# A change to a kernel

A Trainium2 kernel in raw Bass. Each change is traced through the code before it is run; then its result is given, and at the end why.

## The inputs

From the reference program:

~~~python
D_MODEL = 1024
BATCH = 1
SEQ = 512
DEPTH = 1
DEC_BATCH = 1
DEC_SEQ = 1024
PAST_LEN = 128
RMS_EPS = 1e-6
ATT_HEADS = 4
ATT_QK_DIM = 64
ATT_V_DIM = 2 * ATT_QK_DIM
ATT_WIDTH = ATT_HEADS * ATT_V_DIM
ROPE_DIM = ATT_QK_DIM // 4
ROPE_THETA = 500000.0
Q_BLOCK = 128
SSM_HEADS = 8
SSM_HEAD_DIM = 64
SSM_WIDTH = SSM_HEADS * SSM_HEAD_DIM
SSM_GROUPS = 2
SSM_STATE = 128
CONV_WIDTH = 5
CHUNK = 128
DT_MIN = 0.001
DT_MAX = 0.1
MIX_WIDTH = ATT_WIDTH + SSM_WIDTH
Q_COLS = ATT_HEADS * 2 * ATT_QK_DIM
K_COLS = ATT_HEADS * 2 * ATT_QK_DIM
V_COLS = ATT_WIDTH
Z_COLS = SSM_WIDTH
XBC_COLS = SSM_WIDTH + 2 * SSM_GROUPS * SSM_STATE
DT_COLS = 2 * SSM_HEADS
IN_COLS = Q_COLS + K_COLS + V_COLS + Z_COLS + XBC_COLS + DT_COLS
IN_SPLITS = (Q_COLS, Q_COLS + K_COLS, Q_COLS + K_COLS + V_COLS,
             Q_COLS + K_COLS + V_COLS + Z_COLS,
             Q_COLS + K_COLS + V_COLS + Z_COLS + XBC_COLS)
N_EXPERTS = 16
EXPERT_FF = 1024
CAPACITY_FACTOR = 2
~~~

The reference program's inputs, by name, type and shape:

~~~text
x_prompt: float32 [1, 512, 1024]
x_sample: float32 [1, 1024, 1024]
norm1_g: float32 [1, 1024]
w_in: float32 [1, 1024, 3088]
lam_qk: float32 [1, 4, 64]
attn_sub_g: float32 [1, 128]
conv_w: float32 [1, 5, 1024]
conv_b: float32 [1, 1024]
dt_bias: float32 [1, 2, 8]
a_log: float32 [1, 2, 8]
d_skip: float32 [1, 8]
ssm_norm_g: float32 [1, 512]
w_out: float32 [1, 1024, 1024]
norm2_g: float32 [1, 1024]
w_router: float32 [1, 1024, 16]
w_gate: float32 [1, 16, 1024, 1024]
w_up: float32 [1, 16, 1024, 1024]
w_down: float32 [1, 16, 1024, 1024]
final_g: float32 [1024]
~~~

## The kernel

This version passes the check below. Parts that the changes do not touch are left out, as marked.

~~~python
from contextlib import ExitStack
import concourse.bass as bass
from concourse import mybir
ALU = mybir.AluOpType
ACT = mybir.ActivationFunctionType
AX = mybir.AxisListType
F32 = mybir.dt.float32
F32R = mybir.dt.float32r
BF16 = mybir.dt.bfloat16
U32 = mybir.dt.uint32
P = 128
D = 1024
KT = D // P
CW = 256
BLK = 512
# ... lines 16 to 27 left out
NT = 12
CONV_AT = (3, 5, 7, 9, 11, 13, 15, 17)
CHOOSE_AT = (0, 0, 1, 1, 2, 4, 6, 8, 10, 12, 16, 18, 19, 20, 21, 22)
FIRST_CHUNK = {0: 0, 1: 12, 2: 28}
# ... lines 32 to 43 left out
CST = {n: (i * P, i * P + P) for i, n in enumerate(("ident", "cum_f", "cum_b", "neg_f", "neg_b", "rot", "ones"))}
NCST = P * len(CST)
class Order:
    def __init__(self, engine, sem):
        self.engine, self.sem, self.n = engine, sem, 0
    def step(self, ins):
        self.n += 1
        ins.then_inc(self.sem, 1)
    def wait(self):
        self.engine.wait_ge(self.sem, self.n)
    def link(self, ins):
        self.step(ins)
        self.wait()
def hybrid_encoder(nc, x, w_in, w_out, w_moe, params, consts, rope, gains, y):
# ... lines 58 to 60 left out
    def at(name, kb, shape, dt=F32):
        return nc.alloc_sbuf_tensor_at(name, shape, dt, offset=base + int(kb * KB) // 32 * 32)
    def sem(name):
        return ctx.enter_context(nc.semaphore(name))
    with ctx:
        wraw = at("wraw", 0, [P, 2, KT * CW])
        whi = at("whi", 16, [P, 2, KT, CW], F32R)
        wlo = at("wlo", 32, [P, 2, KT, CW], F32R)
# ... lines 69 to 76 left out
        conv_acc = [at("conv_acc0", S0, [P, 1024]), at("conv_acc1", S0 + 16, [P, 1024])]
        cos_t = at("cos_t", S0 + 4, [P, BLK])
        sin_t = at("sin_t", S0 + 6, [P, BLK])
# ... lines 80 to 85 stand in the diff
                for s in range(2)]
        wgtT = at("wgtT", S0 + 16, [P, 2, 1024])
        oatt = at("oatt", S0, [P, 8, 512])
# ... lines 89 to 106 left out
        x0 = at("x0", S0, [P, 8, CW])
# ... lines 108 to 111 left out
        x2 = at("x2", 128, [P, 8, D])
        h2 = at("h2", S0, [P, 4, D])
        h2T = at("h2T", 84, [P, 2, KT, P])
        gain2 = at("gain2", 92, [P, D])
# ... lines 116 to 121 left out
        xe_s = at("xe_s", 48, [P, D])
        xe_p = at("xe_p", 52, [64, D])
        xe_h = at("xe_h", 52, [P, D // 2])
# ... lines 125 to 130 left out
        ye_s = at("ye_s", 88, [P, D])
        ye_p = at("ye_p", 92, [64, D])
        tp = at("tp", 96, [64, 2, 2 * CW])
        whi_x = at("whi_x", 128, [P, 2, KT, CW], F32R)
        wlo_x = at("wlo_x", 144, [P, 2, KT, CW], F32R)
        wraw_x = at("wraw_x", S0, [P, 2, KT * CW])
        old = (MOE_CHUNK % 2, 1 - MOE_CHUNK % 2)
        moe_raw = [wraw[:, old[0], :], wraw[:, old[1], :], wraw_x[:, 0, :], wraw_x[:, 1, :]]
# ... lines 139 to 142 left out
        fin = at("fin", 100, [P, 7, D])
        fix_p = at("fix_p", S0 + 20, [64, D])
        gain = at("gain", 184.5, [P, D])
        junk = at("junk", 188.5, [P, D], BF16)
# ... lines 147 to 150 left out
        small = at("small", o, [P, 8, NT])
# ... lines 152 to 181 left out
        mark2 = at("mark2", o + 4.7, [1, 16])
# ... lines 183 to 189 left out
        h2_dram = nc.dram_tensor("h2_scratch", (NT * P, D), F32).ap()
        h2_halves = h2_dram.rearrange("r (h d) -> (r h) d", h=2)
        acc_dram = nc.dram_tensor("acc_scratch", (NT * P, D), F32).ap()
# ... lines 193 to 198 left out
        ident = c("ident")
        fixed_in = sem("fixed_in")
        gain_in = sem("gain_in")
# ... lines 202 to 207 left out
        xin_in = [sem("xin_in0"), sem("xin_in1")]
# ... lines 209 to 242 left out
                                                            sem("h2_turned"), sem("h2T_out"))
        rows_out = [sem(f"rows_out{i}") for i in range(4)]
# ... lines 245 to 252 stand in the diff
        first_turn, first_hi, first_lo = sem("first_turn"), sem("first_hi"), sem("first_lo")
        tile_done, red_done, silu_done, hm_done = sem("tile_done"), sem("red_done"), sem("silu_done"), sem("hm_done")
# ... lines 255 to 263 left out
        block = ctx.enter_context(nc.Block())
        def place(b, m):
# ... lines 266 to 271 stand in the diff
            return {0: 0, 1: TPB, 2: 0}[b]
        def chunk_used(eng, g):
            if g < 0:
                return
            for s in (1, 0):
                if g >= FIRST_OUT_CHUNK[s] and (s == 1 or g < FIRST_CHUNK[2]):
                    nt = SEQS[s][1]
                    done = 4 * SEQS[0][1] if s else 0
                    eng.wait_ge(op_done, done + nt * (g - FIRST_OUT_CHUNK[s] + 1))
                    return
            b = max(b for b in range(3) if g >= FIRST_CHUNK[b])
            j = g - FIRST_CHUNK[b]
            eng.wait_ge(col_done, NM * b + (2 * j + 2 if j < NCH - 1 else NM))
# ... lines 285 to 309 left out
        def final_tile(n):
            if n < 11:
                return fin[:, n % 7, :]
            return moe_raw[0][:, 0:D]
# ... lines 314 to 317 left out
        def chunk_split(eng, e, j):
            eng.wait_ge(w_lo_done, e * ECH + MOE_CHUNK + j + 1)
# ... lines 320 to 324 left out
        def att_part(nt, jo, i):
            half = i % 2 if jo == 0 else 0
            return pb[out_banks(nt, jo, i)[0]][:, CW * half:CW * half + CW]
        def ssm_part(nt, jo, i, g):
            return pb[out_banks(nt, jo, i)[1]][:, CW * g:CW * g + CW]
# ... lines 330 to 349 left out
        def phase(eng, n, but=None):
            for s in (phase_act, phase_dve, phase_pool):
                if s is not but:
# ... lines 353 to 360 stand in the diff
                    sp.wait_ge(w_lo_done, g - 1)
                sp.dma_start(wraw[:, g % 2, :], src).then_inc(raw_in[g % 2], 16)
            def swap_rows(s, b, m):
                i = m % 2
                if m == 8 and b != 1:
                    sp.wait_ge(tmp_clear, s + 1)
                if m < 10 and b:
                    sp.wait_ge(z_out[i], 16 * 2 * b)
                if m >= 10:
                    sp.wait_ge(rot_out, NR * b + m - 9)
                sp.wait_ge(col_out, NM * b + m + 1)
                for r in (0, 64):
# ... lines 373 to 390 stand in the diff
                    if j == 2:
                        phase(sp, 7 * s + 3)
                        nt = SEQS[s][1]
                        for cc in range(nt):
                            k, ch = 8 * s + cc, nt - 1 - cc
                            if cc >= 2:
                                sp.wait_ge(z_used, k - 1)
                            sp.dma_start(zin[:, k % 2, :].rearrange("p (j l) -> p j l", j=4),
                                         z_dram[blocks[ch // TPB]][:, :, (ch % TPB) * P:(ch % TPB + 1) * P]
                                         ).then_inc(z_in[k % 2], 16)
                    load(FIRST_OUT_CHUNK[s] + j, w_out[j])
            load(MOE_CHUNK, w_moe[0])
            load(MOE_CHUNK + 1, w_moe[1])
            phase(sp, 13)
            for i in (2, 3):
                sp.dma_start(moe_raw[i], w_moe[i]).then_inc(moe_raw_in[i][0], 16)
            def load_moe(e, j):
                sp.wait_ge(w_lo_done, e * ECH + (MOE_CHUNK + j + 1))
                i = ECH * ((j + 4) // ECH) + moe_src[(j + 4) % ECH]
                sp.dma_start(moe_raw[j % 4], w_moe[bass.ds(e * ECH + i, 1), :, :].rearrange("a p n -> (a p) n")
                             ).then_inc(moe_raw_in[j % 4][0], 16)
            def load_final(n):
                if n == 7:
                    sp.wait_ge(y_out, 16 * 4)
                if n >= 6:
                    sp.wait_ge(fss, squared(n - 6))
                sp.dma_start(final_tile(n), acc_dram[final_rows(n), :]).then_inc(y_in[n % 6], 16)
            def store_final(n):
                sp.wait_ge(fy, n + 1)
                sp.dma_start(y[final_rows(n), :], final_tile(n)).then_inc(y_out, 16)
            with sp.Fori(0, LATE) as e:
                for j in range(ECH):
                    load_moe(e, j)
            for j in range(ECH):
                load_moe(LATE, j)
                if j == 5:
                    sp.wait_ge(scattered, LATE + 1)
# ... lines 428 to 430 left out
            for j in range(ECH - 4):
                chunk_split(sp, last, j)
                sp.dma_start(moe_raw[j % 4], w_moe[last * ECH + moe_src[j + 4]]).then_inc(moe_raw_in[j % 4][0], 16)
                if j < 4:
                    store_final(j)
                if j == 5:
                    sp.wait_ge(scattered, last + 1)
                if j >= 5:
                    load_final(j - 1)
            chunk_split(sp, last, 8)
            for n in range(7, NT):
                load_final(n)
            sp.wait_ge(fix_out, 16)
            for n in range(4, NT):
                store_final(n)
            sp.wait_ge(end_out, 32)
        @block.gpsimd
# ... lines 448 to 459 stand in the diff
                if s:
                    phase(pool, ph, phase_pool)
                for b in blocks:
# ... lines 463 to 471 stand in the diff
                        for t in (TPB, TPB + 1):
                            load_tile(t)
                    for at_, m in enumerate(ORDER):
                        if b == 0 and at_ in (10, 22):
                            load_tile(6 if at_ == 10 else 7)
# ... lines 477 to 513 left out
                for d in range(2):
                    own.step(pool.tensor_copy(
                        a_dir[:, d, 0:16 * nt].rearrange("p (t n) -> p t n", n=16)[:, :, 8 * d:8 * d + 8],
                        dts[:, 6, 0:16 * nt].rearrange("p (t n) -> p t n", n=16)[:, :, 8 * d:8 * d + 8]))
                own.step(pool.tensor_copy(ident_r[:, :], ident))
                own.step(pool.tensor_copy(neg_r[:, :], c("neg_b")))
# ... lines 520 to 573 left out
                pool.dma_start(gain2[:, :], gains[1]).then_inc(gain_in, 16)
# ... lines 575 to 635 left out
            pool.dma_start(gain[:, :], gains[2]).then_inc(gain_in, 16)
# ... lines 637 to 660 left out
        def _(act):
            own = Order(act, own_act)
            tables = []
            ended = []
            def split(g):
                act.wait_ge(raw_in[g % 2], 16 * (g // 2 + 1))
                chunk_used(act, g - 2)
# ... lines 668 to 675 stand in the diff
            def tokens_hi(t, parts=(0, 1)):
                toks = slice(t % TPB * P, t % TPB * P + P)
                for q in parts:
                    act.wait_ge(h_turned, 2 * t + q + 1)
                    act.activation(ht_hi[:, 4 * q:4 * q + 4, toks],
                                   turn_bank(t, q).rearrange("p (k n) -> p k n", k=4), ACT.Copy
                                   ).then_inc(ht_hi_done, 1)
            def end():
# ... lines 684 to 686 left out
                act.activation(mark[0:1, 4:5], mark[0:1, 5:6], ACT.Copy).then_inc(phase_act, 1)
            def use_table(function):
                tables.append(function)
                act.activation(mark2[0:1, len(tables):len(tables) + 1], mark2[0:1, 0:1], function)
            def squares(act, s, a):
                t0, nt = SEQS[s][0:2]
                h, i = (4 * a) // nt, (4 * a) % nt
                act.wait_ge(o_scaled, t0 + a + 1)
                if t0 + a:
# ... lines 696 to 709 stand in the diff
            first_split(slice(KT // 2, KT)).then_inc(w_hi_done, 1)
            tokens_hi(0)
            tokens_hi(1)
            rms(2)
            rms(3)
            for s, (t0, nt, blocks, cap) in enumerate(SEQS):
# ... lines 716 to 719 left out
                def k_hi(h, halves):
                    if h >= 2:
                        act.wait_ge(sc_done, 2 * (4 * t0 + nt * (h - 1)))
                    for c_ in halves:
                        act.activation(khl[64 * c_:64 * c_ + 64, h % 2, c_, 0:L], kT[64 * c_:64 * c_ + 64, h, 0:L], ACT.Copy
                                       ).then_inc(khi_done, 1)
                def q_hi(a, pieces):
# ... lines 727 to 729 left out
                    for c_, half in pieces:
                        act.activation(qhl[64 * half:64 * half + 64, a % 2, c_, :],
                                       qT[64 * c_:64 * c_ + 64, h, i * P:i * P + BLK], ACT.Copy
                                       ).then_inc(qhi_done, 1)
                for b in blocks:
                    if b == 0:
# ... lines 736 to 745 stand in the diff
                    else:
                        tokens_hi(10)
                        tokens_hi(11)
                    for at_, m in enumerate(ORDER):
                        n = place(b, m)
                        if at_ % 2 == 0 and at_ < 24:
                            split(FIRST_CHUNK[b] + at_ // 2 + 1)
# ... lines 753 to 757 left out
                        if b == 0 and at_ == 2:
                            act.wait_ge(dt_in, 16)
                            act.activation(w_dt[:, :, 0:16], w_dt_raw[:, :, :], ACT.Copy).then_inc(dt_hi_done, 1)
# ... lines 761 to 777 left out
                        if m < 8:
                            ins = act.activation(xbc[:, m, 2 + tok:2 + tok + BLK], src, ACT.Copy)
                        elif m == DT:
                            r = NR * b + 12
                            act.wait_ge(rot_out, r - 1)
                            ins = act.activation(stage[0:32, r % 2, :], src[0:32, :], ACT.Copy)
                        elif m < 20:
# ... lines 785 to 787 left out
                            ins = act.activation(stage[:, r % 2, :], src, ACT.Copy, scale=0.125 if m < 12 else 1.0)
# ... lines 789 to 803 left out
                for u in range(4 * nt + 2):
                    U = 4 * t0 + u
                    if u < 4 * nt:
                        sl = prob[s][u % 2]
                        for c_ in range(2):
# ... lines 809 to 811 left out
                            act.activation(sl[:, c_, 0:L], psum[:, 1024 * c_:1024 * c_ + L], ACT.Exp,
                                           bias=ostat[:, 0, 2 * (u % 2) + c_:2 * (u % 2) + c_ + 1],
                                           accum_out=ostat[:, 1, 2 * (u % 2) + c_:2 * (u % 2) + c_ + 1]
# ... lines 815 to 817 left out
                    if u >= 2:
# ... lines 819 to 823 left out
                        act.activation(wgtT[:, w % 2, 0:L], psum[:, 2048:2048 + L], ACT.Copy).then_inc(wt_out, 1)
# ... lines 825 to 841 left out
                for i in range(nt):
                    act.wait_ge(ot_done, t0 + i + 1)
                    act.activation(qT[:, :, i * P:(i + 1) * P], pb[4 + i % 2][:, :].rearrange("p (h n) -> p h n", h=4),
                                   ACT.Copy, scale=lamt[:, 8:9]).then_inc(ot_out, 1)
                    if i == nt // 2 - 1:
                        act.wait_ge(dt_v, 4 * s + 4)
                        act.activation(dts[:, 8, 0:16 * nt], dts[:, 3, 0:16 * nt], ACT.Exp).then_inc(own_act, 1)
# ... lines 849 to 888 left out
                for n4 in range(4 * nt):
# ... lines 890 to 893 left out
                    for k in range(4):
                        if n4 == (3 * k + 2 if s else 4 * k + 8):
                            if s == 0:
                                act.wait_ge(yh_done, 4 * (k + 1))
                            act.activation(mix_hi[:, mix_at[k], 0:L], qT[:, k, 0:L], ACT.Copy).then_inc(mix_hi_done, 1)
# ... lines 899 to 914 left out
                for q in range(2 * nh):
                    g, hf = q // nh, q % nh
                    for i in range(2):
                        act.activation(sq[s][q // 2][:, 2 * (q % 2) + i, :], xbc[:, 2 * g + i, 2 + hf * BLK:2 + (hf + 1) * BLK],
                                       ACT.Square).then_inc(sq_done, 1)
# ... lines 920 to 925 left out
                act.activation(sums[0:64 * nh, :], pb[6][0:64 * nh, :], ACT.Copy).then_inc(roots_ready, 1)
# ... lines 927 to 933 left out
                for i in range(nt + 2):
# ... lines 935 to 943 left out
                    if i < nt:
# ... lines 945 to 950 left out
                        act.activation(small[:, 2, i:i + 1], small[:, 1, i:i + 1], ACT.Sqrt).then_inc(rms2_done, 1)
# ... lines 952 to 972 left out
            def turned_out(n, pairs):
                for kk in pairs:
                    act.wait_ge(xturn, n * 4 + kk + 1)
                    act.activation(depth_pair(kk, slice(0, TOK)), turned(kk), ACT.Copy).then_inc(xhi_done, 1)
            def final_square(n):
# ... lines 978 to 991 left out
                act.activation(junk[0:src.shape[0], 0:src.shape[1]], src, ACT.Square, accum_out=out).then_inc(fss, 1)
# ... lines 993 to 995 left out
            def final_stage(e, j):
# ... lines 997 to 999 left out
                if (e, j) == (LATE, 9):
                    roots(1, small[:, 1, 0:4], small[:, 2, 0:4])
                if (e, j) == (LATE + 1, 9):
                    act.wait_ge(fms, 2)
                    act.activation(small[0:64, 6, 1:2], small[0:64, 5, 1:2], ACT.Sqrt)
                    roots(2, small[:, 1, 4:6], small[:, 2, 4:6])
                    for n in (6, 7, 8):
                        final_square(n)
                    roots(3, small[:, 1, 6:9], small[:, 2, 6:9])
            def expert(e, last, unrolled=True):
                act.activation(mark2[0:1, 15:16], mark2[0:1, 0:1], ACT.Silu)
                for j in range(ECH):
                    if not (last and j >= ECH - 2):
# ... lines 1013 to 1016 left out
                        act.activation(moe_hi[i % 4], moe_raw[i % 4].rearrange("p (k n) -> p k n", k=KT), ACT.Copy
# ... lines 1018 to 1023 left out
                    if j in (2, 4, 6, 7):
                        f0 = j - 2 if j < 7 else 6
                        for ft in range(2):
                            act.wait_ge(hm_done, e * 8 + 2 + f0 + ft + 1)
                            act.activation(hid[:, f0 + ft, 0:TOK], hm[:, ft, :], ACT.Copy).then_inc(hhi_done, 1)
# ... lines 1029 to 1032 left out
                    if j in (9, 11) and last:
                        half = (j - 9) // 2
                        act.wait_ge(tile_done, e * TILES + 2 + 16 + (2 if half == 0 else 3))
                        act.activation(tp[:, half, :], down_banks(half)[1][64:P, :], ACT.Copy).then_inc(tp_done, 1)
                        if half == 0:
                            for n in (9, 10, 11):
                                final_square(n)
                            roots(4, small[:, 1, 9:NT], small[:, 2, 9:NT])
                            final_square(13)
                            final_square(14)
                        else:
                            final_square(15)
                            roots(5, small[0:64, 5, 5:6], small[0:64, 6, 5:6])
                            final_square(16)
                            roots(6, small[:, 5, 3:4], small[:, 6, 3:4])
                    elif j in (9, 11):
# ... lines 1049 to 1053 left out
                        act.activation(tp[:, half, :], bank_p[64:P, :], ACT.Copy).then_inc(tp_done, 1)
                        act.activation(ye_s[:, half * BLK:(half + 1) * BLK], bank_s, ACT.Copy,
# ... lines 1056 to 1058 left out
            for q in range(2):
                act.wait_ge(xturn, 2 * q + 2)
                act.activation(first_depths(q, slice(P, TOK)), first_banks(q, slice(P, TOK)), ACT.Copy
# ... lines 1062 to 1067 left out
        def _(dve):
            own = Order(dve, own_dve)
            tt, ts, stt = dve.tensor_tensor, dve.tensor_scalar, dve.scalar_tensor_tensor
            def split(g):
                dve.wait_ge(w_hi_done, g + 1)
                tt(wlo[:, g % 2, :, :], wraw[:, g % 2, :].rearrange("p (k n) -> p k n", k=KT),
# ... lines 1074 to 1076 left out
            def normed(t):
                dve.wait_ge(ss_done, t + 1)
                ts(small[:, 1, t:t + 1], small[:, 0, t:t + 1], 1.0 / D, EPS, ALU.mult, ALU.add).then_inc(ms_done, 1)
# ... lines 1080 to 1087 stand in the diff
                    dve.wait_ge(ht_hi_done, token_step(t, q))
                    at_ = (slice(None), slice(4 * q, 4 * q + 4), slice(t % TPB * P, t % TPB * P + P))
                    tt(ht_lo[at_], turn_bank(t, q).rearrange("p (k n) -> p k n", k=4),
# ... lines 1091 to 1097 left out
            def chosen(s):
# ... lines 1099 to 1103 left out
                own.step(dve.tensor_copy(vb, topv[second, cols][:, ::-1]))
                own.link(dve.tensor_copy(topf[:, cols], topi[:, cols]))
                own.step(tt(m, va, vb, ALU.is_ge))
                rows = (1.0, 2.0)[s]
                own.step(ts(fb, topf[second, cols][:, ::-1], rows, rows * (SEQS[s][0] * P + SEQS[s][1] * P // 2),
                            ALU.mult, ALU.add))
                own.link(ts(fa, fa, rows, rows * SEQS[s][0] * P, ALU.mult, ALU.add))
                own.step(tt(va, va, vb, ALU.max))
                own.link(tt(fa, fa, fb, ALU.subtract))
                own.link(tt(fa, fa, m, ALU.mult))
                if s:
                    own.step(stt(out=half_m[:, 64:P], in0=fa, scalar=1.0, in1=fb, op0=ALU.add, op1=ALU.add))
# ... lines 1116 to 1127 stand in the diff
            dve.wait_ge(w_hi_done, 1)
            first_split(slice(KT // 2, KT)).then_inc(w_lo_done, 1)
            tokens_lo(1)
            normed(2)
            normed(3)
            def lambdas():
                dve.wait_ge(fixed_in, 32)
                lam4 = p_("lam").rearrange("p (i j) -> p i j", i=4)
                own.step(tt(conv_acc[0][:, 0:64], lam4[:, 0, :], lam4[:, 1, :], ALU.mult))
                own.link(tt(conv_acc[0][:, 64:128], lam4[:, 2, :], lam4[:, 3, :], ALU.mult))
                own.step(dve.tensor_reduce(lamt[:, 0:2], conv_acc[0][:, 0:128].rearrange("p (i j) -> p i j", i=2),
# ... lines 1139 to 1145 stand in the diff
                own.link(ts(stat[:, 1, :], stat[:, 0, :], -1.0, None, ALU.mult))
            def selectors():
                own.step(dve.tensor_reduce(head_sel[:, :], ident.rearrange("p (j h) -> p h j", h=4), AX.X, ALU.add))
                own.link(dve.tensor_reduce(row_sel[:, :].rearrange("p (b c) -> p b c", b=2),
                                           ident.rearrange("p (b i c) -> p b c i", b=2, i=2), AX.X, ALU.add))
                own.step(ts(minus_row[:, :], row_sel[:, :], -1.0, None, ALU.mult))
# ... lines 1152 to 1154 left out
            for s, (t0, nt, blocks, cap) in enumerate(SEQS):
# ... lines 1156 to 1159 left out
                for b in blocks:
# ... lines 1161 to 1165 left out
                    if b == blocks[0]:
                        dve.memset(tmp[:, :, :], 0.0).then_inc(tmp_clear, 1)
                        own.step(dve.memset(xbc[:, :, 0:2], 0.0))
# ... lines 1169 to 1178 left out
                    def second_step(m):
                        r = NR * b + min(m - 8, 12)
                        st, bank = stage[:, r % 2, :], pb[4 + r % 2]
                        if m < 16:
                            dve.wait_ge(col_out, NM * b + m + 1)
                            own.step(tt((qT if m < 12 else kT)[:, (m - 8) % 4, tok:tok + BLK], st, cos_t[:, :], ALU.mult))
# ... lines 1185 to 1196 left out
                    for at_, m in enumerate(ORDER):
                        if at_ % 2 and at_ < 24:
                            split(FIRST_CHUNK[b] + at_ // 2 + 1)
# ... lines 1200 to 1404 left out
                def combined(cc):
# ... lines 1406 to 1408 left out
                    for jj in range(4):
                        own.step(stt(out=xbc[:, jj, tk], in0=xbc[:, jj, tk], scalar=p_("d_skip", jj),
# ... lines 1411 to 1445 left out
                for k in range(4, KT):
                    dve.wait_ge(mix_hi_done, KT * s + k + 1)
                    stt(out=mix_lo[:, mix_at[k], 0:L], in0=xbc[:, k - 4, 2:2 + L], scalar=p_("ssm_g", k - 4),
# ... lines 1449 to 1459 left out
                def residual(jo, i):
# ... lines 1461 to 1466 left out
                    a = x2[:, i, jo * CW:(jo + 1) * CW]
# ... lines 1468 to 1471 left out
                    stt(out=a, in0=ssm_part(nt, jo, i, 0), scalar=dts[:, 2, 2 * i:2 * i + 1], in1=a,
                        op0=ALU.mult, op1=ALU.add).then_inc(part_out, 1)
                    dve.wait_ge(part_out, n + 2)
                    stt(out=a, in0=ssm_part(nt, jo, i, 1), scalar=dts[:, 2, 2 * i + 1:2 * i + 2], in1=a,
                        op0=ALU.mult, op1=ALU.add).then_inc(part_out, 1)
                for jo in range(3):
                    for i in range(nt):
                        residual(jo, i)
                        if i == 0:
# ... lines 1481 to 1487 stand in the diff
                    if i == 0:
                        split(FIRST_OUT_CHUNK[s] + 4)
                    if s and i == 2:
                        dve.wait_ge(rt_p, 2)
                        own.step(dve.tensor_copy(gate_s[:, :], pb[5][:, 0:NE]))
                        own.link(dve.tensor_copy(idx_s[:, :], pb[5][:, 16:16 + NE]))
                        dve.tensor_copy(gi_s[:, :], idx_s[:, 0:1]).then_inc(idx_ready, 1)
                    if i >= 1:
# ... lines 1496 to 1498 left out
                        own.link(dve.reciprocal(small[:, 3, j:j + 1], small[:, 2, j:j + 1]))
# ... lines 1500 to 1502 left out
                        stt(out=h2[:, t % 4, :], in0=x2[:, j, :], scalar=small[:, 3, j:j + 1], in1=gain2[:, :],
                            op0=ALU.mult, op1=ALU.mult).then_inc(h2_done, 1)
                    if i < nt:
                        dve.wait_ge(ss2_done, t0 + i + 1)
                        ts(small[:, 1, i:i + 1], small[:, 0, i:i + 1], 1.0 / D, EPS, ALU.mult, ALU.add
# ... lines 1508 to 1521 left out
                own.step(dve.memset(aff[:, :, :, NE:32], 0.0))
# ... lines 1523 to 1541 left out
                own.step(dve.tensor_copy(gate_p[:, :], pb[5][0:64, 0:NE]))
# ... lines 1543 to 1562 left out
            def mean_squares(a, b):
                ts(small[:, 1, a:b], small[:, 0, a:b], 1.0 / D, EPS, ALU.mult, ALU.add).then_inc(fms, 1)
            def roots_in(n, a, b):
                dve.wait_ge(frms, n)
                own.link(dve.reciprocal(small[:, 3, a:b], small[:, 2, a:b]))
# ... lines 1568 to 1570 left out
            def final_stage(e, j):
# ... lines 1572 to 1579 left out
                if (e, j) == (LATE + 1, 9):
# ... lines 1581 to 1586 left out
                    stt(out=fix_p[:, :], in0=fix_p[:, :], scalar=small[0:64, 7, 1:2],
                        in1=gain[0:64, :], op0=ALU.mult, op1=ALU.mult).then_inc(fixed, 1)
# ... lines 1589 to 1605 left out
            def expert(e, last, unrolled=True):
                for j in range(ECH):
# ... lines 1608 to 1652 left out
                    if j in (9, 11) and last:
                        half = (j - 9) // 2
                        if half == 0:
# ... lines 1656 to 1667 left out
                            own.step(ts(small[:, 5, 2:3], small[:, 4, 2:3], 1.0 / D, EPS, ALU.mult, ALU.add))
                            own.link(ts(small[0:64, 5, 4:5], small[0:64, 4, 4:5], 1.0 / D, EPS, ALU.mult, ALU.add))
                        else:
                            end_half(e, 1, 1)
                            end_half(e, 1, 0)
                            for n, (rows, a, col) in enumerate(((64, xe_p, 5), (P, xe_s, 3))):
                                dve.wait_ge(fss, squared(15 + n))
                                stt(out=small[0:rows, 5, col:col + 1], in0=small[0:rows, 4, col:col + 1],
                                    scalar=1.0 / D, in1=small[0:rows, 5, col - 1:col], op0=ALU.mult, op1=ALU.add
                                    ).then_inc(fms, 1)
                                dve.wait_ge(frms, 5 + n)
                                own.link(dve.reciprocal(small[0:rows, 7, col:col + 1], small[0:rows, 6, col:col + 1]))
                                stt(out=a[0:rows, :], in0=a[0:rows, :], scalar=small[0:rows, 7, col:col + 1],
                                    in1=gain[0:rows, :], op0=ALU.mult, op1=ALU.mult).then_inc(end_done, 1)
# ... lines 1682 to 1696 left out
            split(MOE_CHUNK + 1)
            for q in range(2):
                dve.wait_ge(xhi_done, 2 * q + 2)
# ... lines 1700 to 1712 stand in the diff
                return mm(out, wl, xh, start=False, stop=final, **kw)
            def turn_tokens(t):
                pe.wait_ge(hn_done, t + 1)
                if t >= 2:
                    pe.wait_ge(ht_lo_done, token_step(t - 2, 1))
                if t == 5:
                    pe.wait_ge(rot_out, NR - 1)
                for q in range(2):
# ... lines 1721 to 1727 stand in the diff
                if m == DT:
                    for k in ks:
                        mm(bank[0:32, :], w_dt[:, k, :], ht_hi[:, k, :], start=(k == 0), stop=False)
                        last = mm(bank[0:32, :], w_dt[:, k, :], ht_lo[:, k, :], start=False, stop=(k == KT - 1))
                    return last
                g = FIRST_CHUNK[b] + m // 2
# ... lines 1734 to 1738 left out
            for s, (t0, nt, blocks, cap) in enumerate(SEQS):
                ph = 7 * s
                L = nt * P
                for b in blocks:
                    def column_tile(m, toks, ks=range(KT)):
                        return projection_column(b, m, toks, ks)
                    early, late = slice(0, BLK // 2), slice(BLK // 2, BLK)
# ... lines 1746 to 1749 left out
                    if b:
                        pe.wait_ge(w_lo_done, FIRST_CHUNK[b] + 1)
                    if b == 1:
                        pe.wait_ge(ht_lo_done, token_step(5, 0))
                        pe.wait_ge(col_out, NM * b - 3)
                        column_tile(0, early, first)
                        pe.wait_ge(col_out, NM * b - 2)
                        pe.wait_ge(rot_out, NR * b)
                        column_tile(1, early, first)
                        turn_tokens(6)
                        pe.wait_ge(ht_lo_done, token_step(5, 1))
                        column_tile(0, early, second)
                        turn_tokens(7)
                        column_tile(1, early, second)
                    elif b == 2:
                        turn_tokens(10)
# ... lines 1766 to 1779 stand in the diff
                        r = NR * b + min(m - 8, 12)
                        pe.wait_ge(col_out, place(b, m) + 1)
                        for i in range(TPB):
                            at_ = slice(i * P, (i + 1) * P)
                            if m == DT:
                                last = pe.transpose(tile_bank(b, m)[:, 32 * i:32 * i + 32], stage[0:32, r % 2, at_],
                                                    ident[0:32, 0:32])
                            else:
                                if i == 0:
                                    pe.wait_ge(rot_out, r - 1)
                                last = pe.transpose(pb[4 + r % 2][:, at_], stage[:, r % 2, at_], ident)
                        last.then_inc(turn_done, 1)
                    for m in range(22):
                        n = place(b, m)
                        if m % 2 == 0:
                            pe.wait_ge(w_lo_done, FIRST_CHUNK[b] + m // 2 + 1)
                        if n >= 4:
                            pe.wait_ge(col_out, n - 3)
                        column_tile(m, late if m < 2 else slice(0, BLK)).then_inc(col_done, 1)
# ... lines 1799 to 1806 left out
                    column_tile(DT, slice(0, BLK)).then_inc(col_done, 1)
                    pe.wait_ge(w_lo_done, FIRST_CHUNK[b] + NCH)
                    if b == 0:
                        pe.wait_ge(col_out, place(b, 22) - 3)
                    column_tile(22, slice(0, BLK), first)
# ... lines 1812 to 1814 left out
                    column_tile(23, slice(0, BLK), first).then_inc(halves_done, 1)
                    column_tile(22, slice(0, BLK), second).then_inc(col_done, 1)
                    column_tile(23, slice(0, BLK), second).then_inc(col_done, 1)
                pe.wait_ge(col_out, NM * (b + 1) - 2)
                pe.wait_ge(rot_out, NR * (b + 1))
                for u in range(4 * nt + 3):
# ... lines 1821 to 1839 left out
                    if 2 <= u <= 4 * nt + 1:
# ... lines 1841 to 1844 left out
                        for kk in range(nt):
                            last = pe.transpose(psum[:, 2048 + kk * P:2048 + (kk + 1) * P],
                                                prob[s][w % 2][:, 0, kk * P:(kk + 1) * P], ident)
# ... lines 1848 to 2030 left out
                for i in range(nt + 3):
                    if i < nt:
                        project(3, i)
                    if s and i == 1:
                        pe.wait_ge(part_out, 12 * t0 + 9 * nt)
                        pe.transpose(pb[5][:, 0:NE], topv[0:NE, 0:P], ident[0:NE, 0:NE])
                        pe.transpose(pb[5][:, 16:16 + NE], topf[0:NE, 0:P], ident[0:NE, 0:NE]).then_inc(rt_p, 1)
# ... lines 2038 to 2059 left out
                if s == 0:
                    pe.wait_ge(w_lo_done, FIRST_CHUNK[2] + 1)
# ... lines 2062 to 2076 left out
            pe.transpose(pb[5][:, 16:16 + NE], half_m[0:NE, :], ident[0:NE, 0:NE]).then_inc(rt_p, 1)
            phase(pe, 14)
            def turn(n, pairs):
                pe.wait_ge(xs_in, n * 16 + 16)
                pe.wait_ge(xp_in, n * 16 + 16)
                for kk in pairs:
# ... lines 2083 to 2088 left out
                    pe.transpose(pair_out(bank), xe_h[:, kk * P:(kk + 1) * P], ident).then_inc(xturn, 1)
# ... lines 2090 to 2148 left out
def _shape_constants():
    import numpy as np
    i = np.arange(128)
    ident = np.eye(128, dtype=np.float32)
# ... lines 2153 to 2167 left out
    consts = np.concatenate([ident, cum_f, cum_b, (1 - cum_f) * big, (1 - cum_b) * big, rot,
                             np.ones((128, 128), np.float32)], 1).astype(np.float32)
    return consts, np.stack([cos, sin])
def kernel(x_prompt, x_sample, norm1_g, w_in, lam_qk, attn_sub_g, conv_w, conv_b, dt_bias, a_log, d_skip, ssm_norm_g,
# ... lines 2172 to 2176 left out
    A = np.asarray
# ... lines 2178 to 2193 left out
    gains = np.stack([np.broadcast_to(A(g).reshape(1, -1), (128, 1024)) for g in (norm1_g, norm2_g, final_g)])
    consts, rope = _shape_constants()
# ... lines 2196 to 2206 left out
~~~

## The check

Each version is built for the chip and then run in the instruction-level simulator with its race detector on. The run must end, and the outputs must be finite and agree with the reference within bounds. A version can fail by a data race, a semaphore race, a deadlock, NaN or inf, wrong values, a read of memory that it has not written, or a refusal by the build. The simulator fills memory that was never written with NaN and refuses most reads of bytes that still belong to an earlier tile.

## Change 1, to the kernel above

~~~diff
--- before.py
+++ after.py
@@ -80,6 +80,7 @@
         stage = at("stage", S0 + 8, [P, 2, BLK])
         tmp = at("tmp", S0 + 12, [P, 2, BLK])
         xin = at("xin", S0 + 16, [P, 2, D])
+        xin_late = at("xin_late", 96, [P, 2, D])
         khl = at("khl", 48, [P, 2, 2, 1024], F32R)
         qhl = at("qhl", 64, [P, 2, 4, BLK], F32R)
         prob = [[at(f"prob{s}{i}", 16 + 16 * i + 8 * (1 - FIRST_OUT_CHUNK[s] % 2), [P, 2, 1024]) for i in range(2)]
@@ -245,8 +246,7 @@
         lg_done = sem("lg_done")
         rt_v, rt_p = sem("rt_v"), sem("rt_p")
         own_dve, own_act, own_pool = sem("own_dve"), sem("own_act"), sem("own_pool")
-        ident_in = sem("ident_in")
-        half_in = sem("half_in")
+        x0_first, first_in, x1_first = sem("x0_first"), sem("first_in"), sem("x1_first")
         idx_ready, cur_ready = sem("idx_ready"), sem("cur_ready")
         xs_in, xp_in = sem("xs_in"), sem("xp_in")
         xturn, xhi_done, xlo_done = sem("xturn"), sem("xhi_done"), sem("xlo_done")
@@ -266,6 +266,13 @@
             return NM * b + ORDER.index(m)
         def tile_bank(b, m):
             return pb[6 + m % 2 if b and m in (22, 23) else place(b, m) % 4]
+        def x_rows(t):
+            return (xin_late if t in (2, 3) else xin)[:, t % 2, :]
+        def x_landed(eng, t):
+            if t < 2:
+                eng.wait_ge((x0_first, x1_first)[t], 16)
+            else:
+                eng.wait_ge(xin_in[t % 2], 16 * (t // 2))
         def token_step(t, q):
             return 8 + 2 * q + (t - 4) + 1 if t in (4, 5) else 2 * t + q + 1
         def block_tile(b):
@@ -353,8 +360,11 @@
                     eng.wait_ge(s, n)
         @block.sync
         def _(sp):
-            sp.dma_start(ident, consts[:, 0:P]).then_inc(ident_in, 16)
-            sp.dma_start(wraw[:, 0, 0:KT * CW // 2], w_in[0][:, 0:KT * CW // 2]).then_inc(half_in, 16)
+            sp.dma_start(xin[:, 0, :], x[0:P, :]).then_inc(x0_first, 16)
+            sp.dma_start(ident, consts[:, 0:P]).then_inc(first_in, 16)
+            sp.dma_start(wraw[:, 0, 0:KT * CW // 2], w_in[0][:, 0:KT * CW // 2]).then_inc(first_in, 16)
+            sp.dma_start(gain[:, :], gains[0]).then_inc(first_in, 16)
+            sp.dma_start(xin[:, 1, :], x[P:2 * P, :]).then_inc(x1_first, 16)
             sp.dma_start(wraw[:, 0, KT * CW // 2:], w_in[0][:, KT * CW // 2:]).then_inc(raw_in[0], 16)
             def load(g, src):
                 if g >= 2:
@@ -373,18 +383,16 @@
                     for a in (0, 8):
                         sp.dma_start(tmp[r + a:r + a + 8, i, :], stage[r + 8 - a:r + 16 - a, (NR * b + m) % 2, :]
                                      ).then_inc(swapped[i], 16)
-            sp.wait_ge(xin_in[1], 16)
             for s, (_, _, blocks, _) in enumerate(SEQS):
                 for b in blocks:
                     for j in range(NCH):
                         for m in {7: (8,), 8: (9, 10), 9: (11, 12), 10: (13, 14), 11: (15,)}.get(j, ()):
                             swap_rows(s, b, m)
-                        if b == 0 and j == 0:
+                        if b or j:
+                            load(FIRST_CHUNK[b] + j, w_in[j])
+                        if b == 0 and j == 1:
                             sp.dma_start(cst[:, P:NCST], consts[:, P:NCST]).then_inc(fixed_in, 16)
                             sp.dma_start(par[:, :], params).then_inc(fixed_in, 16)
-                        else:
-                            load(FIRST_CHUNK[b] + j, w_in[j])
-                        if b == 0 and j == 1:
                             sp.dma_start(w_dt_raw[:, :, :], w_in[NCH].rearrange("p (k n) -> p k n", k=KT)[:, :, CW - 16:CW]
                                          ).then_inc(dt_in, 16)
                 for j in range(4):
@@ -448,12 +456,12 @@
         def _(pool):
             own = Order(pool, own_pool)
             def load_tile(t):
-                if t >= 2:
+                if t >= 4:
                     pool.wait_ge(h_turned, 2 * (t - 1))
-                pool.dma_start(xin[:, t % 2, :], x[t * P:(t + 1) * P, :]).then_inc(xin_in[t % 2], 16)
-            load_tile(0)
-            pool.dma_start(gain[:, :], gains[0]).then_inc(gain_in, 16)
-            load_tile(1)
+                pool.dma_start(x_rows(t), x[t * P:(t + 1) * P, :]).then_inc(xin_in[t % 2], 16)
+            pool.wait_ge(first_in, 48)
+            load_tile(2)
+            load_tile(3)
             for s, (t0, nt, blocks, cap) in enumerate(SEQS):
                 ph = 7 * s
                 L = nt * P
@@ -463,9 +471,6 @@
                     if b:
                         pool.wait_ge(rot_out, NR * b)
                     c0 = block_tile(b) * P
-                    if b == 0:
-                        load_tile(2)
-                        load_tile(3)
                     pool.dma_start(cos_t[:, :], rope[0][:, c0:c0 + BLK]).then_inc(rope_in, 16)
                     pool.dma_start(sin_t[:, :], rope[1][:, c0:c0 + BLK]).then_inc(rope_in, 16)
                     if b == 0:
@@ -668,8 +673,8 @@
                 act.activation(whi[:, g % 2, :, :], wraw[:, g % 2, :].rearrange("p (k n) -> p k n", k=KT), ACT.Copy
                                ).then_inc(w_hi_done, 1)
             def rms(t):
-                act.wait_ge(xin_in[t % 2], 16 * (t // 2 + 1))
-                act.activation(junk[:, :], xin[:, t % 2, :], ACT.Square, accum_out=small[:, 0, t:t + 1]
+                x_landed(act, t)
+                act.activation(junk[:, :], x_rows(t), ACT.Square, accum_out=small[:, 0, t:t + 1]
                                ).then_inc(ss_done, 1)
                 act.wait_ge(ms_done, t + 1)
                 act.activation(small[:, 2, t:t + 1], small[:, 1, t:t + 1], ACT.Sqrt).then_inc(rms_done, 1)
@@ -696,14 +701,13 @@
                     act.wait_ge(o_summed, t0 + a)
                 act.activation(osq[:, :].rearrange("p (t n) -> p t n", t=4), oatt[:, i:i + 4, h * P:(h + 1) * P],
                                ACT.Square).then_inc(o_squared, 1)
-            act.wait_ge(ident_in, 16)
-            own.link(act.activation(mark2[0:1, 0:1], ident[0:1, 0:1], ACT.Copy))
+            act.wait_ge(own_dve, 1)
             use_table(ACT.Sqrt)
             def first_split(ks):
                 return act.activation(whi[:, 0, ks, :], wraw[:, 0, :].rearrange("p (k n) -> p k n", k=KT)[:, ks, :],
                                       ACT.Copy)
             rms(0)
-            act.wait_ge(half_in, 16)
+            act.wait_ge(first_in, 48)
             own.step(first_split(slice(0, KT // 2)))
             rms(1)
             act.wait_ge(raw_in[0], 16)
@@ -736,10 +740,10 @@
                         tokens_hi(2)
                         tokens_hi(3)
                         act.wait_ge(fixed_in, 32)
-                        act.wait_ge(own_dve, 9)
+                        act.wait_ge(own_dve, 10)
                         act.activation(lamt[:, 2:4], lamt[:, 0:2], ACT.Exp).then_inc(own_act, 1)
                         act.activation(stat[:, 0, :], p_("a_log"), ACT.Exp).then_inc(own_act, 1)
-                        own.n = 4
+                        own.n = 3
                     elif b == 1:
                         tokens_hi(6)
                         tokens_hi(7)
@@ -1080,8 +1084,8 @@
                 dve.wait_ge(rms_done, t + 1)
                 own.link(dve.reciprocal(small[:, 3, t:t + 1], small[:, 2, t:t + 1]))
                 if t == 0:
-                    dve.wait_ge(gain_in, 16)
-                stt(out=xin[:, t % 2, :], in0=xin[:, t % 2, :], scalar=small[:, 3, t:t + 1], in1=gain[:, :],
+                    dve.wait_ge(first_in, 48)
+                stt(out=x_rows(t), in0=x_rows(t), scalar=small[:, 3, t:t + 1], in1=gain[:, :],
                     op0=ALU.mult, op1=ALU.mult).then_inc(hn_done, 1)
             def tokens_lo(t, parts=(0, 1)):
                 for q in parts:
@@ -1116,12 +1120,13 @@
                     own.link(tt(half_m[:, 0:64], fa, fb, ALU.add))
                 else:
                     own.link(tt(fa, fa, fb, ALU.add))
+            own.step(dve.memset(mark2[0:1, 0:1], 1.0))
             own.link(dve.memset(mark[0:1, :], 0.0))
             def first_split(ks):
                 return tt(wlo[:, 0, ks, :], wraw[:, 0, :].rearrange("p (k n) -> p k n", k=KT)[:, ks, :],
                           whi[:, 0, ks, :].bitcast(F32), ALU.subtract)
             normed(0)
-            dve.wait_ge(own_act, 2)
+            dve.wait_ge(own_act, 1)
             own.step(first_split(slice(0, KT // 2)))
             normed(1)
             tokens_lo(0)
@@ -1139,7 +1144,7 @@
                                            AX.X, ALU.add))
                 own.step(ts(lamt[:, 8:9], p_("sub_g"), 1.0 - LAM_INIT, None, ALU.mult))
                 own.step(dve.tensor_reduce(lamt[:, 10:11], c("rot"), AX.X, ALU.add))
-                dve.wait_ge(own_act, 4)
+                dve.wait_ge(own_act, 3)
                 own.wait()
                 own.link(tt(lamt[:, 4:5], lamt[:, 2:3], lamt[:, 3:4], ALU.subtract))
                 own.link(ts(lamt[:, 6:7], lamt[:, 4:5], LAM_INIT, -1.0, ALU.add, ALU.mult))
@@ -1481,7 +1486,7 @@
                             split(FIRST_OUT_CHUNK[s] + jo + 1)
                         if s == 0 and jo == 1 and i in (2, 5):
                             normed(8 if i == 2 else 9)
-                dve.wait_ge(gain_in, 16 * (s + 2))
+                dve.wait_ge(gain_in, 16 * (s + 1))
                 for i in range(nt + 1):
                     if i < nt:
                         residual(3, i)
@@ -1700,13 +1705,13 @@
                 first_low(q, slice(P, TOK)).then_inc(xlo_done, 2)
             with dve.Fori(0, LATE) as e:
                 expert(e, False, False)
-            dve.wait_ge(gain_in, 16 * 4)
+            dve.wait_ge(gain_in, 16 * 3)
             expert(LATE, False)
             expert(NE - 1, True)
         @block.tensor
         def _(pe):
             mm = pe.matmul
-            pe.wait_ge(ident_in, 16)
+            pe.wait_ge(first_in, 48)
             def split3(out, wh, wl, xh, xl, first, final, **kw):
                 mm(out, wh, xh, start=first, stop=False, **kw)
                 mm(out, wh, xl, start=False, stop=False, **kw)
@@ -1721,7 +1726,7 @@
                     for i in range(4):
                         k = 4 * q + i
                         last = pe.transpose(turn_bank(t, q)[:, i * P:(i + 1) * P],
-                                            xin[:, t % 2, k * P:(k + 1) * P], ident)
+                                            x_rows(t)[:, k * P:(k + 1) * P], ident)
                     last.then_inc(h_turned, 1)
             def projection_column(b, m, toks, ks=range(KT)):
                 bank = tile_bank(b, m)
@@ -1766,14 +1771,14 @@
                         phase(pe, ph)
                         turn_tokens(11)
                     else:
-                        pe.wait_ge(own_dve, 3)
+                        pe.wait_ge(own_dve, 4)
                         pe.wait_ge(ht_lo_done, 4)
                         column_tile(0, early, first)
                         pe.wait_ge(w_lo_done, 1)
                         column_tile(0, early, second)
-                        column_tile(1, early)
                         turn_tokens(2)
                         turn_tokens(3)
+                        column_tile(1, early)
                     pe.wait_ge(ht_lo_done, 2 * TPB * (b + 1))
                     pe.wait_ge(fixed_in, 32)
                     def second_step(m):
~~~

### Trace

1. The hunks in order.
- A new SBUF name `xin_late` at 96 KB, two 4 KiB rows, bytes 96 to 104 KB per partition.
- `ident_in`, `half_in` become `x0_first`, `first_in`, `x1_first`.
- `x_rows(t)` picks `xin_late` for t = 2, 3; `x_landed` gives the wait.
- SP now loads x tile 0, `ident`, half of w chunk 0, `gain`, x tile 1.
- SP drops `wait_ge(xin_in[1], 16)`; the constants move after `load(1)`.
- Pool waits `first_in` 48, loads tiles 2 and 3, and waits on `h_turned` only for t >= 4.
- The block-0 loads of tiles 2 and 3 go.
- ACT `rms` uses the helpers.
- ACT start: the mark2 copy is replaced by `wait_ge(own_dve, 1)`; the half wait becomes `first_in` 48.
- ACT: own_dve 9 becomes 10, `own.n` 4 becomes 3.
- DVE: `normed` uses `first_in` and `x_rows`; a memset of mark2 is added; own_act 2 becomes 1 and 4 becomes 3.
- DVE: the gain_in counts drop by 16.
- PE: waits `first_in` 48, transposes `x_rows`, own_dve 3 becomes 4, `column_tile(1, early)` moves after the turns of 2 and 3.

2. Can `first_in` at 48 be met by a partial set? Its increments are three DMAs of 16: ident, half of wraw and gain. Their total is exactly 48, so 48 needs all three complete in any order. The Trainium skill's DMA page warns that DMAs sharing a semaphore make intermediate values ambiguous. No wait here uses 16 or 32. PE, ACT, DVE and Pool all ask for 48. `x0_first` and `x1_first` have one DMA each. Sound.

3. Tile counts on `xin_in`. Tile 2 raises xin_in[0] to 16, and `16 * (t // 2)` gives 16. Tile 3 on [1] likewise. Tile 4 gives 32 on [0], tile 5 gives 32, tile 10 gives 80, the fifth load on that semaphore. Is tile 4's load in flight with tile 2's? It waits `h_turned` 2*3 = 6, meaning tiles 0 to 2 are turned, and turning 2 needed hn_done 3, which came after tile 2 landed. Tile 5 waits 8. Both are separated.

4. Buffer reuse. Tile 4 writes xin[0], last read by tile 0's turn, covered by 6. Tile 5 writes xin[1], last read by tile 1, covered by 8. Tile 6 waits 10, so tile 4 is turned. Tiles 2 and 3 have no earlier occupant of `xin_late`, since they are the first loads there. The DVE in-place write, ACT Square and PE transpose all go through `x_rows`.

5. Who else writes 96 to 104 KB before tile 3 is turned? Printed names: khl 48-64, qhl 64-80, h2T 84-92, gain2 92-96, tp at 96, fin at 100, x2 at 128. All of these are attention-phase or later. The offsets of ht_hi, ht_lo, xbc, qT, kT and the v buffer are in lines 69 to 76, left out. The danger would be `own.step(dve.memset(xbc[:, :, 0:2], 0.0))`, if DVE could reach it before PE turns tile 3. Sizes help: xbc spans about 32 KiB and x2, also 32 KiB, sits at 128. That placement suits xbc but is not shown. If 96 belongs to qT, kT or a column output, the writes follow a column's `col_done`.

6. Do column outputs come late enough? ACT writes xbc or stage, and DVE writes qT/kT, only after a column is complete. In block 0 the first `col_done` is on `column_tile(m, late...)`, after `pe.wait_ge(ht_lo_done, 8)`. That stands after both turns in PE program order, and ht_lo_done 8 itself requires tile 3's turns to be finished. Every column-driven write is therefore behind the last read of `xin_late`.

7. PE move. Does `turn_tokens(2)` depend on column 1? It waits hn_done 3 and ht_lo_done token_step(0,1) = 2. DVE reaches normed(2) after tokens_lo(0), w_lo_done 1 and tokens_lo(1), none of which needs column 1. ACT goes through tokens_hi(0), tokens_hi(1), rms(2), rms(3), also without it. No cycle. `column_tile(1, early)` needs chunk 0's low part, given by `wait_ge(w_lo_done, 1)`, and ht tokens 0 and 1, given by ht_lo_done 4. Column tile 1 starts its own bank 1, and the late half of it still comes afterwards. Tiles 2 and 3 fill token columns that the early slice does not read.

8. own_dve by hand: mark2 memset 1, mark 2, reciprocal of tile 0 3, first_split 4. PE's 4 matches. normed 1, 2, 3 give 5, 6, 7. In `lambdas`: 8, 9, tensor_reduce 10. ACT's Exp of lamt[:, 0:2] waits 10, which matches. ACT's wait for 1 is satisfied by the mark2 memset alone, the first increment of DVE, so `use_table` reads a written 1.0.

9. own_act: first_split step 1, the two Exps 2 and 3. DVE waits 1 before subtracting whi's first half, and 3 in lambdas. `own.n = 3` agrees. Later own_act increments, such as the dts[:, 8] Exp, may have consumers in omitted lines; an absolute count there would be one too high. Nothing printed shows such a wait, so this stays a residual risk.

10. gain_in: remaining increments are gain2 for s = 0 (16), for s = 1 (32), and the last gain (48). The waits are 16*(s+1) and 16*3. They match. The first gain load is covered for DVE by `first_in` at t = 0, and later tiles follow in DVE order.

11. Removed waits. Pool formerly held the cos_t and sin_t loads behind h_turned. These cover S0+4 to S0+8; xin is S0+16 to S0+24, stage S0+8, conv_acc0 S0 to S0+4. No overlap, and nothing in block 0 used them earlier. SP's dropped xin_in[1] wait guarded pacing only: load(1) fills wraw[1] for the first time. fixed_in still totals 32 and dt_in 16.

12. Removed ACT ident wait: ACT no longer reads ident at the start. SP's DMAs before `load(2)` have no waits, so first_in cannot be blocked. Operands are fp32 SBUF as before, and the new memset is one element on partition 0.

13. Weighing: every printed count and ordering agrees. The riskiest new access is Pool's DMA into `xin_late` at 96 KB; column outputs are kept off it by `pe.wait_ge(ht_lo_done, 2 * TPB * (b + 1))`, while the xbc memset rests on an unseen offset. A missed absolute own_act wait would be the other way to fail. The forecast is a pass.

Verdict before the run: it passes the check (chance of passing: 82 in 100).

### Result

The version passed the check. It also gave the right result on a Trainium2 chip.

## Why change 1 passed

A near version read memory that it had not written, or went out of bounds:

~~~text
RuntimeError: Attempt to read data for sbuf tensor mark2_163 (id: 120) accessed memory that's uninitialized
~~~

From that version to this one:

~~~diff
--- before.py
+++ after.py
@@ -702,6 +702,6 @@
                 act.activation(osq[:, :].rearrange("p (t n) -> p t n", t=4), oatt[:, i:i + 4, h * P:(h + 1) * P],
                                ACT.Square).then_inc(o_squared, 1)
+            act.wait_ge(own_dve, 1)
             use_table(ACT.Sqrt)
-            own.n = 1
             def first_split(ks):
                 return act.activation(whi[:, 0, ks, :], wraw[:, 0, :].rearrange("p (k n) -> p k n", k=KT)[:, ks, :],
@@ -741,8 +741,8 @@
                         tokens_hi(3)
                         act.wait_ge(fixed_in, 32)
-                        act.wait_ge(own_dve, 9)
+                        act.wait_ge(own_dve, 10)
                         act.activation(lamt[:, 2:4], lamt[:, 0:2], ACT.Exp).then_inc(own_act, 1)
                         act.activation(stat[:, 0, :], p_("a_log"), ACT.Exp).then_inc(own_act, 1)
-                        own.n = 4
+                        own.n = 3
                     elif b == 1:
                         tokens_hi(6)
@@ -1121,4 +1121,5 @@
                 else:
                     own.link(tt(fa, fa, fb, ALU.add))
+            own.step(dve.memset(mark2[0:1, 0:1], 1.0))
             own.link(dve.memset(mark[0:1, :], 0.0))
             def first_split(ks):
@@ -1126,5 +1127,5 @@
                           whi[:, 0, ks, :].bitcast(F32), ALU.subtract)
             normed(0)
-            dve.wait_ge(own_act, 2)
+            dve.wait_ge(own_act, 1)
             own.step(first_split(slice(0, KT // 2)))
             normed(1)
@@ -1144,5 +1145,5 @@
                 own.step(ts(lamt[:, 8:9], p_("sub_g"), 1.0 - LAM_INIT, None, ALU.mult))
                 own.step(dve.tensor_reduce(lamt[:, 10:11], c("rot"), AX.X, ALU.add))
-                dve.wait_ge(own_act, 4)
+                dve.wait_ge(own_act, 3)
                 own.wait()
                 own.link(tt(lamt[:, 4:5], lamt[:, 2:3], lamt[:, 3:4], ALU.subtract))
@@ -1771,5 +1772,5 @@
                         turn_tokens(11)
                     else:
-                        pe.wait_ge(own_dve, 3)
+                        pe.wait_ge(own_dve, 4)
                         pe.wait_ge(ht_lo_done, 4)
                         column_tile(0, early, first)
~~~

The easiest place to break is the new start of ACT. `use_table` reads `mark2[0:1, 0:1]` as its activation input. The change removes the line that used to fill that element, `own.link(act.activation(mark2[0:1, 0:1], ident[0:1, 0:1], ACT.Copy))`.

Two lines replace it: DVE's `own.step(dve.memset(mark2[0:1, 0:1], 1.0))` and ACT's `act.wait_ge(own_dve, 1)` before `use_table(ACT.Sqrt)`. The memset is DVE's first `own_dve` increment and rides on the writing instruction, so a count of 1 means that the element is written. The extra increment moves PE's wait from 3 to 4 and ACT's Exp wait from 9 to 10.

The near version has neither the memset nor the wait before `use_table(ACT.Sqrt)`. Its message names `mark2` as uninitialized, which fits that read; the message names no instruction, so the exact one is likely. The deciding rule, that a version can fail by a read of memory that it has not written, comes from the stated check and the message.

The moved loads hold too. `first_in` has exactly three DMAs of 16, and every wait on it asks for 48. In block 0, `pe.wait_ge(ht_lo_done, 2 * TPB * (b + 1))` is a wait for 8, so tile 3 is turned before the first `col_done`.

The trace in hindsight. The forecast was right. Step 8 decided it: it found the new writer of `mark2`, its first increment and ACT's wait for 1, and its recount to 4 and 10 agrees with the code. Step 5 rested on the unprinted offset of `xbc`, and step 9 on possible unprinted `own_act` waits; the simulator pass shows that neither fails the check. For the chip, the separate result on a Trainium2 chip shows a right output, though one right output does not prove that every ordering is safe.

To carry over. When a change removes an engine's start-up copy into a scratch element, find who now writes that element before its first read. Then recount every absolute wait on the semaphores that gained or lost an increment.
